# A change to a kernel

A Trainium2 kernel in raw Bass. Each change is traced through the code before it is run; then its result is given, and at the end why.

## The inputs

From the reference program:

~~~python
D_MODEL = 1024
BATCH = 1
SEQ = 1024
DEPTH = 2
GRID_W = 64
CTX_LEN = 256
EPS = 1e-6
NEG_INF = -1e30
HEAD_DIM = 64
N_Q_HEADS = (D_MODEL // 2) // HEAD_DIM
N_KV_HEADS = N_Q_HEADS // 4
Q_GROUP = N_Q_HEADS // N_KV_HEADS
WINDOW = 128
BLOCK = 128
ROPE_BASE = 10000.0
ATT_WIDTH = N_Q_HEADS * HEAD_DIM
KV_WIDTH = N_KV_HEADS * HEAD_DIM
GM_WIDTH = D_MODEL // 2
GM_GROUPS = 8
GM_GROUP_DIM = GM_WIDTH // GM_GROUPS
CHUNK = 128
Q_END = ATT_WIDTH
KV_END = Q_END + 2 * KV_WIDTH
IN_WIDTH = KV_END + 2 * GM_WIDTH
MIX_WIDTH = ATT_WIDTH + GM_WIDTH
POOL_SIZES = (2, 4, 8, 16)
POOL_GROUPS = len(POOL_SIZES)
POOL_GROUP_DIM = D_MODEL // POOL_GROUPS
D_FF_DENSE = 256 * ((8 * D_MODEL // 3 + 255) // 256)
N_EXPERTS = 8
TOP_K = 2
D_FF_EXPERT = 7 * D_MODEL // 2
N_EVEN = (DEPTH + 1) // 2
N_ODD = DEPTH // 2
kernel_name = "hybrid_window_gmlp_pool_moe_dit"
_drawn_inputs = setup_inputs
def setup_inputs(seed: int = 0) -> dict:
    key = jax.random.key(seed)
    ks = jax.random.split(key, 24)
    D = D_MODEL
    f32 = jnp.float32
    nrm = lambda k, shp, s: jax.random.normal(k, shp, f32) * s
    return {
        "x": nrm(ks[0], (BATCH, SEQ, D), 1.0),
        "c": nrm(ks[1], (BATCH, D), 1.0),
        "ctx": nrm(ks[2], (BATCH, CTX_LEN, D), 1.0),
        "c_ctx": nrm(ks[3], (D,), 1.0),
        "w_ada": nrm(ks[4], (DEPTH, D, 6 * D), D ** -0.5),
        "b_ada": nrm(ks[5], (DEPTH, 6 * D), 0.02),
        "w_in": nrm(ks[6], (N_EVEN, D, IN_WIDTH), D ** -0.5),
        "attn_sink": nrm(ks[7], (N_EVEN, N_Q_HEADS), 1.0),
        "gm_gain": 1.0 + nrm(ks[8], (N_EVEN, GM_WIDTH), 0.1),
        "gm_w_s": nrm(ks[9], (N_EVEN, GM_GROUPS, CHUNK, CHUNK), CHUNK ** -0.5),
        "gm_b_s": 1.0 + nrm(ks[10], (N_EVEN, GM_GROUPS, CHUNK), 0.1),
        "w_out": nrm(ks[11], (N_EVEN, MIX_WIDTH, D), MIX_WIDTH ** -0.5),
        "ffn_w_gate": nrm(ks[12], (N_EVEN, D, D_FF_DENSE), D ** -0.5),
        "ffn_w_up": nrm(ks[13], (N_EVEN, D, D_FF_DENSE), D ** -0.5),
        "ffn_w_down": nrm(ks[14], (N_EVEN, D_FF_DENSE, D), D_FF_DENSE ** -0.5),
        "pool_w": nrm(ks[15], (N_ODD, POOL_GROUPS, POOL_GROUP_DIM, POOL_GROUP_DIM), POOL_GROUP_DIM ** -0.5),
        "pool_scale": 1.0 + nrm(ks[16], (N_ODD, D), 0.1),
        "router_w": nrm(ks[17], (N_ODD, D, N_EXPERTS), D ** -0.5),
        "moe_w_gate": nrm(ks[18], (N_ODD, N_EXPERTS, D, D_FF_EXPERT), D ** -0.5),
        "moe_w_up": nrm(ks[19], (N_ODD, N_EXPERTS, D, D_FF_EXPERT), D ** -0.5),
        "moe_w_down": nrm(ks[20], (N_ODD, N_EXPERTS, D_FF_EXPERT, D), D_FF_EXPERT ** -0.5),
        "final_gain": 1.0 + nrm(ks[21], (D,), 0.1),
    }
def setup_inputs(seed=0):
    import zlib
    import numpy as np
    out = dict(_drawn_inputs(seed))
    spreads = {}
    factors = {'attn_sink': 31.127}
    for name, (base, spread) in spreads.items():
        noise = np.random.default_rng([zlib.crc32(name.encode()), seed]).standard_normal(out[name].shape)
        drawn = base * np.exp(spread * noise) if base else spread * noise
        out[name] = __import__('jax').numpy.asarray(drawn.astype(out[name].dtype))
    for name, factor in factors.items():
        out[name] = (out[name] * factor).astype(out[name].dtype)
    return out
~~~

## The kernel

This version passes the check below. Parts that the changes do not touch are left out, as marked.

~~~python
from contextlib import ExitStack
import numpy as np
import concourse.bass as bass
from concourse import mybir
P = 128
D = 1024
SEQ = 1024
CTX_LEN = 256
DEPTH = 2
GRID_W = 64
EPS = 1e-6
NEG_INF = -1e30
HEAD = 64
Q_HEADS = D // 2 // HEAD
# ... lines 15 to 23 left out
N_EXPERTS = 8
# ... lines 25 to 29 left out
KD = D // P
TX = SEQ // P
# ... lines 32 to 34 left out
TOKENS = 512
# ... lines 36 to 80 left out
    def sem(name):
        used.append(nc.alloc_semaphore(f"{phase}_{name}"))
        return used[-1]
    ctx.callback(clear)
    return sem
def modulation_phase(nc, mod, dram, keep, first_load):
    F, R = mybir.dt.float32, mybir.dt.float32r
    ACT, ALU = mybir.ActivationFunctionType, mybir.AluOpType
    ctx = ExitStack()
    with ctx:
        def sb(n, s, d=F):
            return ctx.enter_context(nc.sbuf_tensor(f"mod_{n}", s, d))
        def ps(n, s):
            bank = ctx.enter_context(nc.psum_tensor(f"mod_{n}_ps", [P, 512], F))
            if len(s) == 3:
                return bank[:, 0:s[1] * s[2]].rearrange("p (a b) -> p a b", a=s[1])
            return bank[:, 0:s[1]]
        sem = phase_semaphores(nc, ctx, "mod")
# ... lines 99 to 106 left out
        square = sb("square", [P, D])
# ... lines 108 to 114 left out
        turn_ps = [ps(f"turn{i}", [P, TOKENS]) for i in range(3)]
# ... lines 116 to 119 left out
        squared, rooted, inverted, normed, eps_ok = (sem(n) for n in ("squared", "rooted", "inverted", "normed", "eps_ok"))
        turned, whole, rounded, split = sem("turned"), sem("whole"), sem("rounded"), sem("split")
# ... lines 122 to 183 left out
        def _(act):
# ... lines 185 to 187 left out
            for g, (first, tiles, _) in enumerate(GROUPS):
# ... lines 189 to 194 left out
                act.activation(root[:, first:first + tiles], sums[:, first:first + tiles], ACT.Sqrt, scale=1.0 / D,
                               bias=eps[:, 0:1]).then_inc(rooted, 1)
            act.wait_ge(col_out, CHUNKS)
            i = 0
            for first, tiles, col in GROUPS:
                w = tiles * P
                for k in range(KD):
# ... lines 202 to 204 left out
                    act.activation(x_full[:, i % 2, 0:w], turn_ps[i % 3][:, 0:w], ACT.Identity,
                                   scale=keep["attn_cols"][:, col, k:k + 1], bias=keep["attn_cols"][:, col + 1, k:k + 1])\
# ... lines 207 to 256 left out
def projection_phase(nc, w_in, w_ada, dram, keep):
    F, R = mybir.dt.float32, mybir.dt.float32r
    ACT, ALU = mybir.ActivationFunctionType, mybir.AluOpType
    ctx = ExitStack()
    with ctx:
        def sb(n, s, d=F):
            return ctx.enter_context(nc.sbuf_tensor(f"proj_{n}", s, d))
        def ps(n, s):
            bank = ctx.enter_context(nc.psum_tensor(f"proj_{n}_ps", [P, 512], F))
            if len(s) == 3:
                return bank[:, 0:s[1] * s[2]].rearrange("p (a b) -> p a b", a=s[1])
            return bank[:, 0:s[1]]
        sem = phase_semaphores(nc, ctx, "proj")
        W = 256
# ... lines 271 to 280 left out
        square = sb("square", [P, W])
        out_ps = [ps(f"out{i}", [P, W]) for i in range(4)]
        turn_ps = [ps(f"turn{i}", [P, 4, P]) for i in range(2)]
# ... lines 284 to 290 left out
        rounded, split, mm, turned, turned_out, ready, chain, squared = (
# ... lines 292 to 322 left out
        def _(pe):
            def turn(u):
# ... lines 325 to 410 left out
            def link(ins):
                chain_n[0] += 1
                ins.then_inc(chain, 1)
                dve.wait_ge(chain, chain_n[0])
# ... lines 415 to 499 left out
def attention_phase(nc, sink, w_ada, b_ada, gm, dram, keep):
    F, R = mybir.dt.float32, mybir.dt.float32r
    ACT, ALU, AX = mybir.ActivationFunctionType, mybir.AluOpType, mybir.AxisListType
    ctx = ExitStack()
    with ctx:
        def sb(n, s, d=F):
            return ctx.enter_context(nc.sbuf_tensor(f"att_{n}", s, d))
        def ps(n, s):
            return ctx.enter_context(nc.psum_tensor(f"att_{n}_ps", s, F))
        sem = phase_semaphores(nc, ctx, "att")
# ... lines 510 to 531 left out
        turn_ps = ps("turn", [P, 1024])
        out_ps = [ps(f"out{i}", [P, 512]) for i in range(2)]
        ld, made, scored, chain, minus_ok, exp_ok = (sem(n) for n in ("ld", "made", "scored", "chain", "minus", "exp"))
        turned, copied, valued, scaled, inverse_ok, written = (
            sem(n) for n in ("turned", "copied", "valued", "scaled", "inverse_ok", "written"))
# ... lines 537 to 539 left out
        STEPS = [(n, h) for n in range(TX) for h in range(Q_HEADS)]
# ... lines 541 to 577 left out
        def _(pe):
# ... lines 579 to 596 left out
            def turn(s):
# ... lines 598 to 657 left out
            def link(ins):
                chain_n[0] += 1
                ins.then_inc(chain, 1)
                dve.wait_ge(chain, chain_n[0])
# ... lines 662 to 764 left out
def mixer_output_phase(nc, gm, ffn_w, dram, keep):
    F, R = mybir.dt.float32, mybir.dt.float32r
    ACT, ALU = mybir.ActivationFunctionType, mybir.AluOpType
    ctx = ExitStack()
    with ctx:
        def sb(n, s, d=F):
            return ctx.enter_context(nc.sbuf_tensor(f"mix_{n}", s, d))
        def ps(n, s):
            bank = ctx.enter_context(nc.psum_tensor(f"mix_{n}_ps", [P, 512], F))
            if len(s) == 3:
                return bank[:, 0:s[1] * s[2]].rearrange("p (a b) -> p a b", a=s[1])
            return bank[:, 0:s[1]]
        sem = phase_semaphores(nc, ctx, "mix")
# ... lines 778 to 785 left out
        bias, vec, w_s_t = keep["gm_bias"], keep["vec"], keep["w_s_t"]
# ... lines 787 to 794 left out
        x_norm = [keep["x_first"][:, t, :] for t in range(TILES_PASS)] + [x_late[i][:, :] for i in range(2)] * 2
# ... lines 796 to 798 left out
        turn_ps = [ps(f"turn{i}", [P, 4, P]) for i in range(2)]
        y_ps = [ps(f"y{i}", [P, 512]) for i in range(4)]
# ... lines 801 to 804 left out
        turned, cat_rounded, cat_split, y_mm, y_read, x_ok, squared, s_root, s_rstd, x_normed = (
            sem(n) for n in ("turned", "cat_rounded", "cat_split", "y_mm", "y_read", "x_ok", "squared", "s_root",
                             "s_rstd", "x_normed"))
        x_st = keep["x_st"]
        tok_turned, tok_whole, tok_rounded, tok_split = (sem(n) for n in ("tok_turned", "tok_whole", "tok_rounded", "tok_split"))
# ... lines 810 to 849 left out
        def _(pe):
# ... lines 851 to 863 left out
            def turn(t):
# ... lines 865 to 925 left out
        def _(act):
# ... lines 927 to 940 left out
            def norm(t):
                act.wait_ge(x_ok, t + 1)
                if t >= TILES_PASS + 2:
                    act.wait_ge(x_st[t % 2], stores(t - 2))
                act.activation(x_norm[t], x_new[t % 2][:, :], ACT.Square, accum_out=ssum[:, t:t + 1]).then_inc(squared, 1)
                act.wait_ge(squared, t + 1)
                act.activation(sroot[:, t:t + 1], ssum[:, t:t + 1], ACT.Sqrt, scale=1.0 / D, bias=eps[:, 0:1]).then_inc(s_root, 1)
                act.wait_ge(s_rstd, t + 1)
                act.activation(x_norm[t], x_new[t % 2][:, :], ACT.Copy, scale=srstd[:, t:t + 1]).then_inc(x_normed, 1)
            def ready_tokens(k):
                if k == 0:
                    act.wait_ge(col_ok, 1)
                act.wait_ge(tok_turned, k + 1)
                act.activation(ffn_x_raw[:, k, 1, :], tok_ps[k % 2][:, :], ACT.Identity, scale=ffn_cols[:, 0, k:k + 1],
                               bias=ffn_cols[:, 1, k:k + 1]).then_inc(tok_whole, 1)
                act.wait_ge(tok_whole, k + 1)
                act.activation(ffn_x[:, k, 0, :], ffn_x_raw[:, k, 1, :], ACT.Copy).then_inc(tok_rounded, 1)
# ... lines 958 to 960 left out
            for half in range(2):
                act.wait_ge(gate_mm, half + 1)
                act.activation(keep["gate0"][:, half * 512:(half + 1) * 512], gate_ps[half][:, :], ACT.Copy).then_inc(gate_ok, 1)
# ... lines 964 to 973 left out
        def _(dve):
            dve.memset(eps[:, :], EPS).then_inc(eps_ok, 1)
            def rest_w(b):
                k = slice(b * KB, (b + 1) * KB)
                dve.wait_ge(w_rounded, b + 1)
                dve.tensor_tensor(w_lo[:, k, :], w_raw[:, k, :], w_hi[:, k, :].bitcast(F), ALU.subtract).then_inc(w_split, 1)
# ... lines 980 to 984 left out
            def rest_half(t, half):
                dve.wait_ge(cat_rounded, 2 * t + half + 1)
                dve.tensor_tensor(cat_lo[t % 2][:, 4 * half:4 * half + 4, :], by_feature(t, half),
                                  cat_hi[t % 2][:, 4 * half:4 * half + 4, :].bitcast(F), ALU.subtract).then_inc(cat_split, 1)
# ... lines 989 to 1000 left out
            def add(t):
# ... lines 1002 to 1007 left out
                x.then_inc(y_read, 1)
                dve.wait_ge(y_read, t + 1)
                dve.wait_ge(x_ld[t % 2], 16 * (t // 2 + 1))
                dve.tensor_tensor(x_new[t % 2][:, :], gated[:, :], x_new[t % 2][:, :], ALU.add).then_inc(x_ok, 1)
            def norm(t):
                dve.wait_ge(s_root, t + 1)
                dve.reciprocal(srstd[:, t:t + 1], sroot[:, t:t + 1]).then_inc(s_rstd, 1)
            def split_tokens(k):
                dve.wait_ge(tok_rounded, k + 1)
                dve.tensor_tensor(ffn_x[:, k, 1, :], ffn_x_raw[:, k, 1, :], ffn_x[:, k, 0, :].bitcast(F), ALU.subtract)\
                   .then_inc(tok_split, 1)
# ... lines 1019 to 1033 left out
            for t in range(TX):
                if t + 1 < TX:
                    rest_cat(t + 1)
                for ks in TOKENS_AT.get(t, ()):
                    for k in ks:
                        split_tokens(k)
                if t == 0:
# ... lines 1041 to 1047 stand in the diff
    with ctx:
        def sb(n, s, d=F):
            return ctx.enter_context(nc.sbuf_tensor(f"pool_{n}", s, d))
        def ps(n, s):
            bank = ctx.enter_context(nc.psum_tensor(f"pool_{n}_ps", [P, 512], F))
            if len(s) == 3:
                return bank[:, 0:s[1] * s[2]].rearrange("p (a b) -> p a b", a=s[1])
            return bank[:, 0:s[1]]
        sem = phase_semaphores(nc, ctx, "pool")
# ... lines 1057 to 1060 left out
        band, edge, weights, x_norm = (keep[n] for n in ("pool_band", "pool_edge", "pool_weights", "xn_rows"))
        shift, scale, gate, scales = (sb(n, [P, D]) for n in ("shift", "scale", "gate", "scales"))
        x = keep["pool_x"]
        h = [keep["x_first"][:, i, :] for i in range(READY)]
        h_hi, h_lo = keep["pool_h_hi"], sb("h_lo", [P, TX, D], R)
        band_hi, band_lo = sb("band_hi", [P, G, 3, P], R), sb("band_lo", [P, G, 3, P], R)
        edge_hi = sb("edge_hi", [P, G, 2, P], R)
        scaled = sb("scaled", [P, D])
        square = [sb(f"square{i}", [P, D])[:, :] for i in range(2)]
        diff = [sb(f"diff{i}", [P, D]) for i in range(2)]
        diff_t = [sb(f"diff_t{i}", [P, KD, P]) for i in range(2)]
# ... lines 1072 to 1086 stand in the diff
        @block.sync
        def _(sp):
            for t in (*range(READY, TX), *range(READY)):
                sp.dma_start(x[:, t, :], dram["x2"][t * P:(t + 1) * P, :]).then_inc(x_ld[t], 16)
                if t == READY:
                    for i, to in enumerate((shift, scale)):
# ... lines 1093 to 1098 stand in the diff
                sp.dma_start(dram["xn"][t * P:(t + 1) * P, :], x_norm[:, t, :]).then_inc(x_st, 16)
        @block.tensor
        def _(pe):
# ... lines 1102 to 1121 left out
            def turn(t):
                for half in range(2):
# ... lines 1124 to 1129 left out
                    m.then_inc(turned, 1)
            def project(t):
                pe.wait_ge(turned_out, 2 * t + 2)
                if t >= 2:
                    pe.wait_ge(y_read, t - 1)
                for g in range(G):
                    bank = y_ps[2 * (t % 2) + g * GD // 512]
# ... lines 1137 to 1142 left out
            for t in range(TX):
                if t + 1 < TX:
                    difference(t + 1)
                turn(t)
# ... lines 1147 to 1152 stand in the diff
                i = which * TX + t
                n = t if which else t - READY
                if n:
                    act.wait_ge(squared[which], n)
                act.activation(square[which], x[:, t, :], ACT.Square, accum_out=sums[:, i:i + 1]).then_inc(squared[which], 1)
                act.wait_ge(squared[which], n + 1)
                act.activation(root[:, i:i + 1], sums[:, i:i + 1], ACT.Sqrt, scale=1.0 / D, bias=eps[:, 0:1]).then_inc(rooted[which], 1)
            def round_h(t):
                if t >= READY:
                    act.wait_ge(h_ok, t + 1 - READY)
                act.activation(h_hi[:, t, :], h[t % READY], ACT.Copy).then_inc(h_rounded, 1)
# ... lines 1164 to 1166 left out
            def copy(t):
                for half in range(2):
                    act.wait_ge(diffed, 2 * t + half + 1)
                    if t >= 2:
                        act.wait_ge(turned, 2 * (t - 1))
                    act.activation(diff[t % 2][:, half * 512:(half + 1) * 512], diff_ps[half][:, :], ACT.Copy)\
                       .then_inc(copied, 1)
            def copy_turned(t):
                for half in range(2):
                    act.wait_ge(turned, 2 * t + half + 1)
                    if t >= 2:
# ... lines 1178 to 1183 stand in the diff
                act.wait_ge(ready[1], t + 1)
                act.activation(x_norm[:, t, :], x[:, t, :], ACT.Copy, scale=rstd[:, TX + t:TX + t + 1]).then_inc(normed, 1)
            round_h(0)
            act.activation(band_hi[:, :, :, :], band[:, :, :, :], ACT.Copy).then_inc(tables_ok, 1)
            round_h(1)
            act.activation(edge_hi[:, :, :, :], edge[:, :, :, :], ACT.Copy).then_inc(tables_ok, 1)
# ... lines 1190 to 1194 left out
            for t in range(TX):
# ... lines 1196 to 1198 left out
                    round_h(t + LEAD - 1)
                if t + 1 < TX:
                    copy(t + 1)
# ... lines 1202 to 1209 stand in the diff
            def link(ins):
                chain_n[0] += 1
                ins.then_inc(chain, 1)
                dve.wait_ge(chain, chain_n[0])
            def norm(which, t):
                i = which * TX + t
                n = t if which else t - READY
                dve.wait_ge(rooted[which], n + 1)
                dve.reciprocal(rstd[:, i:i + 1], root[:, i:i + 1]).then_inc(ready[which], 1)
                dve.wait_ge(ready[which], n + 1)
            def modulate(t):
                norm(0, t)
                if t > READY:
                    dve.wait_ge(h_ok, t - READY)
# ... lines 1224 to 1226 left out
                dve.tensor_tensor(h[t % READY], scaled[:, :], shift[:, :], ALU.add).then_inc(h_ok, 1)
# ... lines 1228 to 1230 left out
            def split_h(t):
                dve.wait_ge(h_rounded, t + 1)
                dve.tensor_tensor(h_lo[:, t, :], h[t % READY], h_hi[:, t, :].bitcast(F), ALU.subtract).then_inc(h_split, 1)
# ... lines 1234 to 1244 left out
            link(dve.tensor_scalar(scale[:, :], scale[:, :], 1.0, None, ALU.add))
            modulate(READY)
            for t in range(TX):
# ... lines 1248 to 1251 left out
                if t + LEAD <= TX:
                    split_h(t + LEAD - 1)
                if t == 0:
# ... lines 1255 to 1260 stand in the diff
                for half in range(2):
                    cols = slice(half * 512, (half + 1) * 512)
                    m = dve.tensor_tensor(gated[:, cols], y_ps[2 * (t % 2) + half][:, :], scales[:, cols], ALU.mult)
                m.then_inc(y_read, 1)
# ... lines 1265 to 1274 stand in the diff
    with ctx:
        def sb(n, s, d=F):
            return ctx.enter_context(nc.sbuf_tensor(f"route_{n}", s, d))
        def ps(n, s):
            bank = ctx.enter_context(nc.psum_tensor(f"route_{n}_ps", [P, 512], F))
            if len(s) == 3:
                return bank[:, 0:s[1] * s[2]].rearrange("p (a b) -> p a b", a=s[1])
# ... lines 1282 to 1296 stand in the diff
        chosen = [sb(f"chosen{i}", [P, TX, E]) for i in range(TOP_K)]
        either = sb("either", [P, TX, E])
        ranks = sb("ranks", [P, TX, E])
        totals = sb("totals", [P, TX, E])
        running = sb("running", [P, TX + 1, E])
        small = {n: sb(n, [P, E]) for n in ("over", "passes", "any", "half", "room", "gap2")}
        ends = sb("ends", [P, E])
        starts = sb("starts", [P, E])
        slots = sb("slots", [P, TX, E])
        picked = sb("picked", [P, TX, E])
# ... lines 1307 to 1310 left out
        M = MAX_PASSES_PAD
        started, ended, here, part, counts = (sb(n, [P, M, E]) for n in ("started", "ended", "here", "part", "counts"))
        count, above, table_f = sb("count", [P, M]), sb("above", [P, M, len(WIDTHS)]), sb("table_f", [P, 2, M])
        width_of = sb("width_of", [P, len(WIDTHS)])
        half_of, halves = sb("half_of", [P, TOKENS // ROUND]), sb("halves", [P, E, TOKENS // ROUND])
# ... lines 1316 to 1318 left out
        upto, ended_by = sb("upto", [P, E, E]), sb("ended_by", [P, E, E])
        hot = sb("hot", [P, TOP_K * TX, LISTED_TILES])
        in_tile = sb("in_tile", [P, TOP_K * TX, 2, LISTED_TILES])
        above_lane = sb("above_lane", [P, TOP_K * TX])
# ... lines 1323 to 1343 stand in the diff
            sp.dma_start(pass_of[:, :], dram["count_up"][0:M].partition_broadcast(P)).then_inc(ld, 16)
            sp.dma_start(width_of[:, :], dram["width_starts"].partition_broadcast(P)).then_inc(ld, 16)
            sp.dma_start(half_of[:, :], dram["half_starts"].partition_broadcast(P)).then_inc(ld, 16)
            sp.dma_start(spare_starts[:, :], dram["spare_starts"].partition_broadcast(P)).then_inc(ld, 16)
            sp.dma_start(lanes[:, :], dram["lanes"].partition_broadcast(P)).then_inc(ld, 16)
            sp.dma_start(tile_starts[:, :], dram["tile_starts"].partition_broadcast(P)).then_inc(ld, 16)
            sp.wait_ge(keep["pool_stored"], 32 * TX)
        @block.gpsimd
        def _(pool):
# ... lines 1353 to 1382 stand in the diff
            pe.matmul(rank_ps[:, :], before[:, :], flat, start=True, stop=True)
            pe.matmul(total_ps[:, :], ones[:, :], flat, start=True, stop=True).then_inc(ranked, 1)
            pe.wait_ge(weighted, TOP_K * TX)
            for m in range(TOP_K * TX):
                if m % 4 == 0:
                    pe.wait_ge(placed, m // 4 + 1)
                last = pe.matmul(list_ps[:, 0:2 * LISTED_TILES], on_lane[:, m, :],
                                 in_tile[:, m, :, :].rearrange("p a l -> p (a l)"), start=(m == 0), stop=(m == TOP_K * TX - 1))
# ... lines 1391 to 1401 stand in the diff
            weight = keep["weight"][:, :, :].rearrange("p i t -> p (i t)")
            for m in range(TOP_K * TX):
                act.activation(in_tile[:, m, 1, :], hot[:, m, :], ACT.Copy, scale=weight[:, m:m + 1]).then_inc(weighted, 1)
        @block.vector
        def _(dve):
            chain_n = [0]
            def link(ins):
                chain_n[0] += 1
                ins.then_inc(chain, 1)
# ... lines 1411 to 1425 stand in the diff
            for t in range(TX):
# ... lines 1427 to 1432 stand in the diff
            link(m)
            dve.tensor_tensor(either[:, :, :], chosen[0][:, :, :], chosen[1][:, :, :], ALU.add).then_inc(either_ok, 1)
            dve.tensor_tensor(gap[:, :], best[:, :, 1], best[:, :, 0], ALU.subtract).then_inc(gap_ok, 1)
            dve.wait_ge(exp_ok, 1)
# ... lines 1437 to 1442 stand in the diff
            for t in range(TX):
                link(dve.tensor_tensor(running[:, t + 1, :], running[:, t, :], totals[:, t, :], ALU.add))
# ... lines 1445 to 1447 left out
            dve.tensor_scalar(small["over"][:, :], chose, float(TOKENS), None, ALU.is_gt)
            dve.tensor_tensor(halves[:, :, :], chose.unsqueeze(2).to_broadcast([P, E, TOKENS // ROUND]),
                              half_of[:, :].unsqueeze(1).to_broadcast([P, E, TOKENS // ROUND]), ALU.is_gt)
# ... lines 1451 to 1453 left out
            link(dve.tensor_scalar(small["gap2"][:, :], small["half"][:, :], float(-ROUND), float(TOKENS), ALU.mult, ALU.add))
            link(dve.tensor_tensor(small["gap2"][:, :], small["gap2"][:, :], small["over"][:, :], ALU.mult))
            link(dve.tensor_scalar(small["room"][:, :], small["gap2"][:, :], -1.0, float(TOKENS), ALU.mult, ALU.add))
            link(dve.tensor_tensor(ended_by[:, :, :], upto[:, :, :], small["passes"][:, :].unsqueeze(1).to_broadcast([P, E, E]),
# ... lines 1458 to 1473 left out
            dve.tensor_tensor(hot[:, :, :], tile_base[:, :].unsqueeze(2).to_broadcast([P, M2, L]),
                              tile_starts[:, 0:L].unsqueeze(1).to_broadcast([P, M2, L]), ALU.is_equal).then_inc(hot_ok, 1)
# ... lines 1476 to 1483 left out
            for m in range(0, M2, 4):
                dve.tensor_tensor(on_lane[:, m:m + 4, :], lane_no[:, m:m + 4].unsqueeze(2).to_broadcast([P, 4, P]),
                                  lanes[:, :].unsqueeze(1).to_broadcast([P, 4, P]), ALU.is_equal).then_inc(placed, 1)
# ... lines 1487 to 1505 left out
            dve.wait_ge(listed, 1)
# ... lines 1507 to 1509 left out
def output_phase(nc, keep, out):
    F, I = mybir.dt.float32, mybir.dt.int32
    ACT, ALU = mybir.ActivationFunctionType, mybir.AluOpType
    ctx = ExitStack()
    with ctx:
        def sb(n, s, d=F):
            return ctx.enter_context(nc.sbuf_tensor(f"out_{n}", s, d))
        sem = phase_semaphores(nc, ctx, "out")
        N = TILES_PASS
        gain = keep["out_gain"]
        square = [sb(f"square{i}", [P, D]) for i in range(2)]
# ... lines 1521 to 1527 left out
        def _(pool):
# ... lines 1529 to 1531 left out
            for t in range(N):
                pool.wait_ge(done, t + 1)
                pool.indirect_dma_start(whole, bass.IndirectOffsetOnAxis(ap=keep["row_now"][:, t:t + 1], axis=0), x[t], None,
                                        bounds_check=SEQ - 1, oob_is_err=False).then_inc(written, 16)
# ... lines 1536 to 1562 left out
def expert_mlp_phase(nc, name, shape, weights, columns, ident, rows_of, y_rows, table, aside=None, gate_row=None, results=None, y_out=None, x_rows=None, early=None, pooled=None, x2=None, pool_mod=None):
    F, R = mybir.dt.float32, mybir.dt.float32r
# ... lines 1565 to 1568 left out
    with ctx:
        def sb(n, s, d=F):
            return ctx.enter_context(nc.sbuf_tensor(f"{name}_{n}", s, d))
        def ps(n):
            return ctx.enter_context(nc.psum_tensor(f"{name}_{n}", [P, TOKENS], F))
# ... lines 1574 to 1576 left out
        sem = phase_semaphores(nc, ctx, name)
# ... lines 1578 to 1600 left out
        y_ps = [ps(f"y{i}") for i in range(4)]
# ... lines 1602 to 1605 left out
        if table is None:
            pool_x_ld, pool_mod_ld, pool_squared, pool_rooted, pool_ready, pool_scaled, pool_h = (
                sem(n) for n in ("pool_x_ld", "pool_mod_ld", "pool_sq", "pool_root", "pool_ready", "pool_scaled", "pool_h"))
            pool_h_in, pool_square, pool_shift, pool_scale = x_rows, y_out[:, 1, :], y_out[:, 2, :], y_out[:, 3, :]
# ... lines 1610 to 1702 left out
        def _(sp):
# ... lines 1704 to 1718 left out
            def expert_of(p):
# ... lines 1720 to 1967 left out
        def _(act):
# ... lines 1969 to 1998 left out
            def ready_tokens(p):
                act.wait_ge(u_done, p * C * FB + U0)
                act.wait_ge(h_split, p * C * FB + H0)
                for k in range(KD):
                    act.wait_ge(x_turned, p * KD + k + 1 + X0)
                    act.wait_ge(x_split, p * KD + k - 1 + 2)
                    act.activation(x_full[:, k % 2, :], x_ps[k % 4][:, :], ACT.Identity,
                                   scale=columns[:, 0, k:k + 1], bias=columns[:, 1, k:k + 1]).then_inc(x_whole, 1)
# ... lines 2007 to 2035 left out
            def one_pass(p, width, narrow, load_width):
# ... lines 2037 to 2058 left out
                def pooled_roots():
                    act.wait_ge(pool_squared, TILES_PASS)
                    act.wait_ge(pool_ready, 1)
                    act.activation(pooled["early_root"][:, :], pooled["early_sums"][:, :], ACT.Sqrt, scale=1.0 / D,
                                   bias=pooled["early_eps"][:, 0:1]).then_inc(pool_rooted, 1)
# ... lines 2064 to 2102 left out
        def _(dve):
# ... lines 2104 to 2161 left out
            def split_tokens(p, k):
                dve.wait_ge(x_rounded, p * KD + k + 1)
                dve.tensor_tensor(x[:, k, 1, :], x_full[:, k % 2, :], x[:, k, 0, :].bitcast(F),
                                  ALU.subtract).then_inc(x_split, 1)
# ... lines 2166 to 2296 left out
def backbone(nc, a, tables, out):
    F, R, I = mybir.dt.float32, mybir.dt.float32r, mybir.dt.int32
    dram = dict(tables)
    for name, shape, dtype in (("pool_mod", [4, D], F), ("x2", [SEQ, D], F), ("x3", [SEQ + TOKENS, D], F),
                               ("xn", [SEQ + TOKENS, D], F)):
        dram[name] = nc.dram_tensor(f"scratch_{name}", shape, dtype).ap()
    outer = ExitStack()
    with outer:
        outer.enter_context(nc.allow_non_contiguous_dma(reason="small vectors and tables, one number to a partition"))
        def sb(stack, n, s, d=F):
            return stack.enter_context(nc.sbuf_tensor(n, s, d))
        keep = {
            "ident": sb(outer, "ident", [P, P]),
            "ffn_cols": sb(outer, "ffn_cols", [P, 3, KD]),
            "moe_cols": sb(outer, "moe_cols", [P, 3, KD]),
            "weight": sb(outer, "weight", [P, TOP_K, TX]),
            "token_of": sb(outer, "token_of", [P, LISTED_TILES], I),
# ... lines 2314 to 2317 left out
            "tokens": sb(outer, "tokens", [P, TX], I),
# ... lines 2319 to 2326 left out
        with left:
            keep["attn_cols"] = left.enter_context(nc.sbuf_tensor("attn_cols", [P, 4, KD], F))
            keep["c_silu"] = left.enter_context(nc.sbuf_tensor("c_silu", [P, 2, KD], F))
            with right:
# ... lines 2331 to 2358 left out
                keep["ffn_first_raw"] = nc.alloc_sbuf_tensor_at("ffn_first_raw", [P, KD, 2, CHUNK_FF], F,
                                                                offset=keep["ffn_x_at"] + KD * 2 * TOKENS * 4)
# ... lines 2361 to 2379 left out
        pooling, wide = ExitStack(), D // groups
        with pooling:
# ... lines 2382 to 2384 left out
            keep["pool_stored"] = pooling.enter_context(nc.semaphore("pool_stored"))
            keep["early_eps"] = sb(pooling, "early_eps", [P, 1])
            for name in ("early_sums", "early_root", "early_rstd"):
                keep[name] = sb(pooling, name, [P, TILES_PASS])
            keep["pool_edge"] = sb(pooling, "pool_edge", [P, groups, 2, P])
            sb(pooling, "to_x_first", [P, (x_first_at - nc.sbuf_base) // 4])
            sb(pooling, "x_first_place", [P, TILES_PASS, D])
            for name, shape in (("pool_band", [P, groups, 3, P]),
                                ("pool_weights", [P, groups, wide // P, wide])):
                keep[name] = sb(pooling, name, shape)
            tables_aside = (
# ... lines 2396 to 2398 left out
                *((dram["xn"][SEQ + i * P:SEQ + (i + 1) * P, :].rearrange("p (k q) -> p k q", q=P),
                   keep["ident"][:, :].unsqueeze(1).to_broadcast([P, KD, P])) for i in range(TILES_PASS)))
# ... lines 2401 to 2411 stand in the diff
                pool.wait_ge(picked, p + 1)
            pool.sem_inc(gathered, 1)
            rows = bass.IndirectOffsetOnAxis(ap=keep["token_now"][:, t:t + 1], axis=0)
            return pool.indirect_dma_start(to, None, dram["xn"][0:SEQ, :], rows, bounds_check=SEQ - 1, oob_is_err=False)
        class results:
            weight_now = keep["weight_now"]
            spare_rows = [dram["x3"][SEQ + t:SEQ + t + 1, :] for t in range(TILES_PASS)]
# ... lines 2419 to 2430 left out
            def finish_rows(pool):
                ALU = mybir.AluOpType
                tiles, square, gain = keep["out_early"][:, 0:2, :], keep["out_early"][:, 2, :], keep["out_gain"]
                mean, guess, part = (keep["out_norm"][:, i * TX:(i + 1) * TX] for i in range(3))
                whole = out.rearrange("a (t p) d -> (a t) p d", p=P)
                chain_n = [0]
                def link(ins):
                    chain_n[0] += 1
                    ins.then_inc(keep["out_chain"], 1)
                    pool.wait_ge(keep["out_chain"], chain_n[0])
# ... lines 2441 to 2512 left out
~~~

## The check

Each version is built for the chip and then run in the instruction-level simulator with its race detector on. The run must end, and the outputs must be finite and agree with the reference within bounds. A version can fail by a data race, a semaphore race, a deadlock, NaN or inf, wrong values, a read of memory that it has not written, or a refusal by the build. The simulator fills memory that was never written with NaN and refuses most reads of bytes that still belong to an earlier tile.

## Change 1, to the kernel above

~~~diff
--- before.py
+++ after.py
@@ -1041,7 +1041,7 @@
                     dve.wait_ge(gate_ok, 2)
                 add(t)
                 norm(t)
-def pool_phase(nc, pool_scale, ident, dram, keep):
+def pool_phase(nc, pool_scale, router_w, ident, dram, keep):
     F, R = mybir.dt.float32, mybir.dt.float32r
     ACT, ALU = mybir.ActivationFunctionType, mybir.AluOpType
     ctx = ExitStack()
@@ -1072,15 +1072,32 @@
         gated = sb("gated", [P, D])
         sums, root, rstd = (sb(n, [P, 2 * TX]) for n in ("sums", "root", "rstd"))
         eps = sb("eps", [P, 1])
+        E = N_EXPERTS
+        router, router_scaled = sb("router", [P, KD, E]), sb("router_scaled", [P, KD, E])
+        router_parts = sb("router_parts", [P, KD, 2 * E], R)
+        offset = sb("offset", [P, E])
         diff_ps = [ps(f"diff{i}", [P, 512]) for i in range(2)]
         turn_ps = [ps(f"turn{i}", [P, 4, P]) for i in range(2)]
         y_ps = [ps(f"y{i}", [P, 512]) for i in range(4)]
+        STEPS = 2 * KD
+        shift_wide = scaled[:, :].rearrange("p (k q) -> p k q", k=KD)
+        logits_t = square[0][0:2 * E, :]
+        token_ps = [diff_ps[0][:, :], diff_ps[1][:, :], turn_ps[0].rearrange("p a b -> p (a b)")]
+        logit_t_ps = [turn_ps[1].rearrange("p a b -> p (a b)"), y_ps[0]]
+        logit_ps = y_ps[1][:, 0:TX * 2 * E].rearrange("p (t e) -> p t e", t=TX)
+        offset_ps = y_ps[1][:, TX * 2 * E:TX * 2 * E + E]
+        def token_part(part, i):
+            return h_lo[:, 4 * part + i // 2 % 4, (i % 2) * TOKENS:(i % 2 + 1) * TOKENS]
         turned, turned_out = sem("turned"), sem("turned_out")
         mod_ld, out_ld, added = (sem(n) for n in ("mod_ld", "out_ld", "added"))
         x_st = keep["pool_stored"]
         x_ld = [sem(f"x_ld{t}") for t in range(TX)]
         squared, rooted, ready = ([sem(f"{n}{i}") for i in range(2)] for n in ("squared", "rooted", "ready"))
         h_rounded, h_split, tables_ok, band_ok = sem("h_rounded"), sem("h_split"), sem("tables_ok"), sem("band_ok")
+        router_ld, router_ok, router_rounded, router_split, tok_turned, tok_rounded, tok_split = (
+            sem(n) for n in ("router_ld", "router_ok", "router_rounded", "router_split", "tok_turned", "tok_rounded", "tok_split"))
+        logit_t_mm, logit_t_out, logit_mm, offset_mm, logit_chain = (
+            sem(n) for n in ("logit_t_mm", "logit_t_out", "logit_mm", "offset_mm", "logit_chain"))
         chain, eps_ok, scaled_ok, h_ok, diffed, copied, y_mm, y_read, x_ok, normed = (
             sem(n) for n in ("chain", "eps_ok", "scaled_ok", "h_ok", "diffed", "copied", "y_mm", "y_read", "x_ok", "normed"))
         block = ctx.enter_context(nc.Block())
@@ -1093,6 +1110,7 @@
                         sp.dma_start(to[:, :], dram["pool_mod"][i, :].partition_broadcast(P)).then_inc(mod_ld, 16)
             sp.dma_start(gate[:, :], dram["pool_mod"][2, :].partition_broadcast(P)).then_inc(out_ld, 16)
             sp.dma_start(scales[:, :], pool_scale[0, :].partition_broadcast(P)).then_inc(out_ld, 16)
+            sp.dma_start(router[:, :, :], router_w.rearrange("a (k p) e -> p (a k) e", p=P)).then_inc(router_ld, 16)
             for t in range(TX):
                 sp.wait_ge(normed, t + 1)
                 sp.dma_start(dram["x3"][t * P:(t + 1) * P, :], x[:, t, :]).then_inc(x_st, 16)
@@ -1147,6 +1165,36 @@
                 if t:
                     project(t - 1)
             project(TX - 1)
+            def logits_of(i):
+                g, k = divmod(i, KD)
+                pe.wait_ge(tok_rounded, i + 1)
+                pe.matmul(logit_t_ps[g][0:2 * E, :], router_parts[:, k, :], token_part(0, i), start=(k == 0), stop=False)
+                pe.wait_ge(tok_split, i + 1)
+                m = pe.matmul(logit_t_ps[g][0:2 * E, :], router_parts[:, k, :], token_part(1, i), start=False, stop=(k == KD - 1))
+                if k == KD - 1:
+                    m.then_inc(logit_t_mm, 1)
+            pe.wait_ge(router_split, 1)
+            pe.wait_ge(y_read, TX - 1)
+            for i in range(STEPS):
+                g, k = divmod(i, KD)
+                if k == 0:
+                    pe.wait_ge(normed, 4 * g + 4)
+                if i >= 3:
+                    pe.wait_ge(tok_split, i - 2)
+                for t in range(4):
+                    m = pe.transpose(token_ps[i % 3][:, t * P:(t + 1) * P], x_norm[:, 4 * g + t, k * P:(k + 1) * P], ident[:, :])
+                m.then_inc(tok_turned, 1)
+                if i == 2:
+                    for j in range(KD):
+                        m = pe.matmul(offset_ps, shift_wide[:, j, :], router[:, j, :], start=(j == 0), stop=(j == KD - 1))
+                    m.then_inc(offset_mm, 1)
+                if i >= 1:
+                    logits_of(i - 1)
+            logits_of(STEPS - 1)
+            for t in range(TX):
+                pe.wait_ge(logit_t_out, t // 4 + 1)
+                m = pe.transpose(logit_ps[:, t, :], logits_t[:, t * P:(t + 1) * P], ident[0:2 * E, 0:2 * E])
+            m.then_inc(logit_mm, 1)
         @block.scalar
         def _(act):
             def sum_squares(which, t):
@@ -1178,6 +1226,9 @@
                         act.wait_ge(y_mm, t - 1)
                     act.activation(diff_t[t % 2][:, 4 * half:4 * half + 4, :], turn_ps[half][:, :, :], ACT.Copy)\
                        .then_inc(turned_out, 1)
+            def round_tokens(i):
+                act.wait_ge(tok_turned, i + 1)
+                act.activation(token_part(0, i), token_ps[i % 3], ACT.Copy).then_inc(tok_rounded, 1)
             def norm(t):
                 act.wait_ge(x_ok, t + 1)
                 sum_squares(1, t)
@@ -1202,8 +1253,15 @@
                 copy_turned(t)
                 if t >= 2:
                     norm(t - 2)
+                if t == 5:
+                    act.wait_ge(router_ok, 1)
+                    act.activation(router_parts[:, :, 0:E], router_scaled[:, :, :], ACT.Copy).then_inc(router_rounded, 1)
             norm(TX - 2)
+            for i in range(4):
+                round_tokens(i)
             norm(TX - 1)
+            for i in range(4, STEPS):
+                round_tokens(i)
         @block.vector
         def _(dve):
             chain_n = [0]
@@ -1255,6 +1313,8 @@
                     dve.wait_ge(out_ld, 32)
                 if t < READY:
                     dve.wait_ge(x_ld[t], 16)
+                if t == TX - 1:
+                    norm(1, t - 1)
                 dve.wait_ge(y_mm, t + 1)
                 if t:
                     dve.wait_ge(x_ok, t)
@@ -1265,10 +1325,40 @@
                 dve.wait_ge(y_read, t + 1)
                 link(dve.tensor_tensor(gated[:, :], gated[:, :], gate[:, :], ALU.mult))
                 dve.tensor_tensor(x[:, t, :], x[:, t, :], gated[:, :], ALU.add).then_inc(x_ok, 1)
-                if t:
+                if 0 < t < TX - 1:
                     norm(1, t - 1)
+                if t == 3:
+                    dve.wait_ge(router_ld, 16)
+                    dve.tensor_tensor(router_scaled[:, :, :], router[:, :, :], keep["moe_cols"][:, 0, :].unsqueeze(2).to_broadcast([P, KD, E]),
+                                      ALU.mult).then_inc(router_ok, 1)
+                    dve.tensor_copy(shift_wide, keep["moe_cols"][:, 1, :].unsqueeze(2).to_broadcast([P, KD, P]))
+                if t == 6:
+                    dve.wait_ge(router_rounded, 1)
+                    dve.tensor_tensor(router_parts[:, :, E:2 * E], router_scaled[:, :, :], router_parts[:, :, 0:E].bitcast(F),
+                                      ALU.subtract).then_inc(router_split, 1)
+            def split_tokens(i):
+                dve.wait_ge(tok_rounded, i + 1)
+                dve.tensor_tensor(token_part(1, i), token_ps[i % 3], token_part(0, i).bitcast(F), ALU.subtract).then_inc(tok_split, 1)
+            def logits_out(g):
+                dve.wait_ge(logit_t_mm, g + 1)
+                dve.tensor_copy(logits_t[:, g * TOKENS:(g + 1) * TOKENS], logit_t_ps[g][0:2 * E, :]).then_inc(logit_t_out, 1)
+            for i in range(4):
+                split_tokens(i)
             norm(1, TX - 1)
-def routing_phase(nc, router_w, dram, keep):
+            for i in range(4, STEPS):
+                split_tokens(i)
+                if i == KD + 1:
+                    dve.wait_ge(offset_mm, 1)
+                    dve.tensor_copy(offset[:, :], offset_ps).then_inc(logit_chain, 1)
+                    logits_out(0)
+            logits_out(1)
+            dve.wait_ge(logit_mm, 1)
+            dve.wait_ge(logit_chain, 1)
+            logits = keep["logits"][:, :, :]
+            dve.tensor_tensor(logits, logit_ps[:, :, 0:E], offset[:, :].unsqueeze(1).to_broadcast([P, TX, E]), ALU.add).then_inc(logit_chain, 1)
+            dve.wait_ge(logit_chain, 2)
+            dve.tensor_tensor(logits, logits, logit_ps[:, :, E:2 * E], ALU.add)
+def routing_phase(nc, dram, keep):
     F, I = mybir.dt.float32, mybir.dt.int32
     ACT, ALU, AX = mybir.ActivationFunctionType, mybir.AluOpType, mybir.AxisListType
     ctx = ExitStack()
@@ -1282,15 +1372,11 @@
             return bank[:, 0:s[1]]
         sem = phase_semaphores(nc, ctx, "route")
         E = N_EXPERTS
-        router = sb("router", [P, KD, E])
         before = sb("before", [P, P])
         ones = sb("ones", [P, P])
         expert_of = sb("expert_of", [P, E])
         pass_of = sb("pass_of", [P, MAX_PASSES_PAD])
-        logits_t = sb("logits_t", [E, SEQ])
-        x = keep["xn_rows"]
-        h = [sb(f"h{i}", [P, TOKENS]) for i in range(2 * KD)]
-        logits = sb("logits", [P, TX, E])
+        logits = keep["logits"]
         best = sb("best", [P, TX, E])
         best_at = sb("best_at", [P, TX, E], mybir.dt.uint32)
         best_f = sb("best_f", [P, TX, E])
@@ -1323,21 +1409,15 @@
         on_lane = sb("on_lane", [P, TOP_K * TX, P])
         lane_no = sb("lane_no", [P, TOP_K * TX])
         token_f = sb("token_f", [P, TX])
-        turn_ps = [ps(f"turn{i}", [P, TOKENS]) for i in range(3)]
-        logit_t_ps = [ps(f"logit_t{g}", [P, TOKENS]) for g in range(2)]
-        logit_ps = ps("logit", [P, TX, E])
+        list_ps = ps("list", [P, TOKENS])
         rank_ps = ps("rank", [P, TX * E])
         total_ps = ps("total", [P, TX * E])
-        list_ps = turn_ps[0]
-        ld, turned, h_ok, logit_mm, chain, exp_ok, either_ok, ranked, placed, listed = (
-            sem(n) for n in ("ld", "turned", "h_ok", "logit_mm", "chain", "exp_ok", "either_ok", "ranked",
-                             "placed", "listed"))
-        gap_ok, logit_t_mm, logit_t_out, router_ld = (sem(n) for n in ("gap_ok", "logit_t_mm", "logit_t_out", "router_ld"))
+        ld, chain, exp_ok, either_ok, ranked, placed, listed, gap_ok = (
+            sem(n) for n in ("ld", "chain", "exp_ok", "either_ok", "ranked", "placed", "listed", "gap_ok"))
         hot_ok, weighted = sem("hot_ok"), sem("weighted")
         block = ctx.enter_context(nc.Block())
         @block.sync
         def _(sp):
-            sp.dma_start(router[:, :, :], router_w.rearrange("a (k p) e -> p (a k) e", p=P)).then_inc(router_ld, 16)
             for to, name in ((before[:, :], "before"), (ones[:, :], "ones"), (keep["tokens"][:, :], "tokens")):
                 sp.dma_start(to, dram[name]).then_inc(ld, 16)
             sp.dma_start(expert_of[:, :], dram["count_up"][0:E].partition_broadcast(P)).then_inc(ld, 16)
@@ -1353,30 +1433,6 @@
             pool.memset(keep["moe_rows"][:, :, :], 0.0)
         @block.tensor
         def _(pe):
-            def logits_of(i):
-                g, k = divmod(i, KD)
-                if i == 0:
-                    pe.wait_ge(router_ld, 16)
-                pe.wait_ge(h_ok, i + 1)
-                m = pe.matmul(logit_t_ps[g][0:E, :], router[:, k, :], h[i][:, :], start=(k == 0), stop=(k == KD - 1))
-                if k == KD - 1:
-                    m.then_inc(logit_t_mm, 1)
-            for g in range(2):
-                for k in range(KD):
-                    i = g * KD + k
-                    if i >= 3:
-                        pe.wait_ge(h_ok, i - 2)
-                    for t in range(4):
-                        m = pe.transpose(turn_ps[i % 3][:, t * P:(t + 1) * P], x[:, 4 * g + t, k * P:(k + 1) * P],
-                                         keep["ident"][:, :])
-                    m.then_inc(turned, 1)
-                    if i >= 1:
-                        logits_of(i - 1)
-            logits_of(2 * KD - 1)
-            for t in range(TX):
-                pe.wait_ge(logit_t_out, t // 4 + 1)
-                m = pe.transpose(logit_ps[:, t, :], logits_t[:, t * P:(t + 1) * P], keep["ident"][0:E, 0:E])
-            m.then_inc(logit_mm, 1)
             pe.wait_ge(ld, 16 * 10)
             pe.wait_ge(either_ok, 1)
             flat = either[:, :, :].rearrange("p t e -> p (t e)")
@@ -1391,11 +1447,6 @@
             last.then_inc(listed, 1)
         @block.scalar
         def _(act):
-            for i in range(2 * KD):
-                k = i % KD
-                act.wait_ge(turned, i + 1)
-                act.activation(h[i][:, :], turn_ps[i % 3][:, :], ACT.Identity, scale=keep["moe_cols"][:, 0, k:k + 1],
-                               bias=keep["moe_cols"][:, 1, k:k + 1]).then_inc(h_ok, 1)
             act.wait_ge(gap_ok, 1)
             act.activation(gap_exp[:, :], gap[:, :], ACT.Exp).then_inc(exp_ok, 1)
             act.wait_ge(hot_ok, 1)
@@ -1411,15 +1462,6 @@
                 dve.wait_ge(chain, chain_n[0])
             def over_tiles(ap):
                 return ap.unsqueeze(1).to_broadcast([P, TX, E])
-            for g in range(2):
-                dve.wait_ge(logit_t_mm, g + 1)
-                dve.tensor_copy(logits_t[:, g * TOKENS:(g + 1) * TOKENS], logit_t_ps[g][0:E, :]).then_inc(logit_t_out, 1)
-            dve.wait_ge(ld, 16 * 10)
-            dve.tensor_copy(token_f[:, :], keep["tokens"][:, :])
-            dve.tensor_tensor(upto[:, :, :], expert_of[:, :].unsqueeze(2).to_broadcast([P, E, E]),
-                              expert_of[:, :].unsqueeze(1).to_broadcast([P, E, E]), ALU.is_ge)
-            dve.wait_ge(logit_mm, 1)
-            link(dve.tensor_copy(logits[:, :, :], logit_ps[:, :, :]))
             for t in range(TX):
                 m = dve.max(best[:, t, :], logits[:, t, :])
             link(m)
@@ -1427,6 +1469,7 @@
                 m = dve.max_index(best_at[:, t, :], best[:, t, :], logits[:, t, :])
             link(m)
             link(dve.tensor_copy(best_f[:, :, :], best_at[:, :, :]))
+            dve.wait_ge(ld, 16 * 10)
             for i in range(TOP_K):
                 m = dve.tensor_tensor(chosen[i][:, :, :], best_f[:, :, i:i + 1].to_broadcast([P, TX, E]),
                                       over_tiles(expert_of[:, :]), ALU.is_equal)
@@ -1437,6 +1480,9 @@
             link(dve.tensor_scalar(gap_1[:, :], gap_exp[:, :], 1.0, None, ALU.add))
             link(dve.reciprocal(keep["weight"][:, 0, :], gap_1[:, :]))
             dve.tensor_tensor(keep["weight"][:, 1, :], gap_exp[:, :], keep["weight"][:, 0, :], ALU.mult)
+            dve.tensor_copy(token_f[:, :], keep["tokens"][:, :])
+            dve.tensor_tensor(upto[:, :, :], expert_of[:, :].unsqueeze(2).to_broadcast([P, E, E]),
+                              expert_of[:, :].unsqueeze(1).to_broadcast([P, E, E]), ALU.is_ge)
             dve.wait_ge(ranked, 1)
             dve.tensor_copy(totals[:, :, :].rearrange("p t e -> p (t e)"), total_ps[:, :])
             link(dve.memset(running[:, 0, :], 0.0))
@@ -2401,11 +2447,12 @@
             expert_mlp_phase(nc, "ffn", (SEQ // TOKENS, FF_DENSE // CHUNK_FF), (a["ffn_w_gate"], a["ffn_w_up"], a["ffn_w_down"]),
                              keep["ffn_cols"], keep["ident"], token_tile, tile_rows(dram["x2"]), None, tables_aside,
                              y_out=keep["dense_rows"], x_rows=keep["x_first"], early=keep, pooled=keep, x2=dram["x2"], pool_mod=dram["pool_mod"])
+            keep["logits"] = sb(pooling, "logits", [P, TX, N_EXPERTS])
             keep["pool_h_hi"] = nc.alloc_sbuf_tensor_at("pool_h_hi", [P, TX, D], R, offset=nc.sbuf_base)
             keep["xn_rows"] = sb(pooling, "xn_rows", [P, TX, D])
             keep["pool_x"] = sb(pooling, "pool_x", [P, TX, D])
-            pool_phase(nc, a["pool_scale"], keep["ident"], dram, keep)
-            routing_phase(nc, a["router_w"], dram, keep)
+            pool_phase(nc, a["pool_scale"], a["router_w"], keep["ident"], dram, keep)
+            routing_phase(nc, dram, keep)
         def slot_tile(pool, p, t, to):
             if t == 0:
                 pool.tensor_copy(keep["token_now"][:, :], keep["token_of"][:, bass.ds(p * TILES_PASS, TILES_PASS)]).then_inc(picked, 1)
~~~

### Trace

1. Hunks in order.
   - `pool_phase` takes `router_w`.
   - New SBUF: `router`, `router_scaled`, `router_parts`, `offset`. New views: `shift_wide` over `scaled`, `logits_t` over `square[0]`, `token_part` over `h_lo`. PSUM views: `token_ps` (diff0, diff1, turn0), `logit_t_ps` (turn1, y0), `logit_ps` and `offset_ps` (y1). Twelve semaphores.
   - SP loads the router.
   - PE gets sixteen transpose/matmul steps, offset matmuls and eight final transposes.
   - ACT gets `round_tokens` and the router rounding at t == 5.
   - DVE gets an earlier `norm(1, 6)`, router work at t == 3 and 6, `split_tokens`, `logits_out` and two final adds.
   - Routing loses all of that and reads `keep["logits"]`; `token_f`, `upto` and the `ld` wait move.
   - `keep["logits"]` is allocated before `pool_h_hi`.

2. Algebra. The old h was scale·x + shift, multiplied by router. The new form is x·(scale·router) plus shift·router. The stationary `router_parts[:, k, :]` is [128, 16], the moving operand [128, 512], the output 16 rows. Rows 0-7 hold the high part and rows 8-15 the rest, each times token high plus token rest. The last two adds give `0:E` + offset + `E:2 * E`. `offset_ps` has `shift_wide[:, j, :]` as lhsT and `router[:, j, :]` as rhs, so [128, 8] with the same sum in every row. All four products are present, so precision stays close to fp32.

3. Router readiness. DVE at t=3 waits `router_ld` 16, a single DMA, and signals `router_ok`. ACT at t=5 waits 1 and rounds; DVE at t=6 waits `router_rounded` 1 and signals `router_split`; PE waits 1. The copy to `shift_wide` has no increment, but it precedes the `router_split` instruction on DVE, whose queue is strict FIFO, with semaphore waits between. The PE offset read is therefore behind it.

4. Is `scaled` free at t=3? `modulate` writes it. `modulate(READY)` is before the loop; the remaining calls and LEAD are in omitted lines. `split_h(t + LEAD - 1)` is printed. If an in-loop call serves tile t+LEAD, LEAD=4 ends the calls at t=3, before the new code; a smaller LEAD could clobber the copy. The printed lines do not decide this, and it stays a residual risk. DVE's earlier reads of `scaled` lie behind `y_read` and `chain` waits.

5. `norm(1, t - 1)` now runs at loop ends for t=1..6 (tiles 0..5), at the top of t=7 (tile 6), and tile 7 after four splits. ACT `norm(6)` waits `x_ok` 7, given at DVE t=6, and raises `rooted[1]` to 7; DVE at t=7 answers with `ready[1]` 7 before waiting `y_mm` 8. ACT can then enter `round_tokens(0)`. PE meanwhile finishes `project(7)`, which needs `turned_out` 16 from ACT's t=7 trip and `y_read` 6. No cycle.

6. Is there a deadlock in the token steps? PE i=0 needs `router_split` 1, `y_read` 7 and `normed` 4, all met. Steps 0 and 1 transpose freely, step 2 after `logits_of(0)`; i=3 waits `tok_split` 1. DVE finishes t=7, then splits 0..3 as ACT rounds 0..3. ACT `norm(7)` needs `x_ok` 8, already given, then `ready[1]` 8, which DVE gives after split 3. PE at i=5 waits `tok_rounded` 5 inside `logits_of(4)`; ACT reaches it after `norm(7)`. At i=8 `normed` 8 is met. The last wait, `tok_split` 16, comes from DVE's final trip. DVE's pause at i=9 needs `logit_t_mm` 1 from `logits_of(7)`, issued in PE step 8. The chain completes.

7. PSUM banks. Before i=0, diff0 and diff1 were read by ACT `copy(7)`; the following `turn(7)` and `project(7)` need that data, though the exact wait in `turn` is omitted. The turn banks are released by `turned_out` 16. Banks y0 and y1 serve even t; the last is t=6, released by `y_read` 7. Tile 7 uses y2 and y3, never reused here. PE step i waits `tok_split` i-2, so split(i-3) has left bank i%3. Split waits `tok_rounded`, so ACT and DVE never read one bank together. No collision.

8. Bank y1: the offset group's eight matmuls run back to back at i=2. The final transposes later write columns 0..127 there. DVE copies `offset_ps` before `logits_out(0)`, whose `logit_t_out` 1 releases the first transpose, so that read is past. The Trainium skill's PSUM page says `first_mm` clears bits across the bank, not data; no offset matmul follows. The group in turn1 has that bank to itself, and the one in y0 likewise.

9. `token_part` slots: 8 per part, 2 KiB each, index i mod 8. ACT round(8) overwrites slot 0 after `tok_turned` 9. Step 8's transposes follow `logits_of(6)`, hence `logits_of(0)`, and matmuls complete in program order by the TensorE page. DVE's reading of slot 0 finished by `tok_split` 6. DVE split(8) waits `tok_rounded` 9, which carries the same order. At i=0 every `difference` read of `h_lo` precedes `tok_turned` 1. At i=15 slot 7 is covered equally.

10. `logits_t` is rows 0..15 of `square[0]`, used by ACT only for `which` 0. Those squares precede `rooted[0]`, on which DVE waited in `norm(0, t)`. Columns 0..511 are written by `logits_out(0)`, the rest by `logits_out(1)`; transposes t=0..3 wait 1, t=4..7 wait 2. Input [16, 128] with `ident[0:16, 0:16]` gives [128, 16].

11. `pool_h_hi` shares its start with `xn_rows`. The logits allocation is made before `nc.sbuf_base` is taken, so both still coincide and logits lie outside them. No new reader of `h_hi` appears. Operands are legal: each DVE op has one PSUM input, GpSimd touches no PSUM, and the float32r matmul operands were written as float32r.

12. The last DVE add has no increment, and routing's first `dve.max` reads it in the next `Block`. `logit_chain` 2 protects the in-place operand. The phase boundary's barrier and `clear` are not printed; if it did not drain compute engines this would be a same-engine hazard. This can be neither confirmed nor followed to a failure.

13. Routing: `ld` gets 3 + 7 DMAs = 160, equal to `16 * 10`. `expert_of` is first used after the wait. `upto` and `token_f` are now written before `ranked`, and `upto` is read only after several links. `best` and `max_index` stay linked. `list_ps` has its own bank; the removed `logit_mm`, `turned` and `h_ok` have no printed waiter left.

14. `moe_cols` is read a phase earlier; its writer is omitted, but no printed pool-phase line writes it. Space grows by 256+256+512+32+256 = 1312 bytes a partition; the total cannot be formed.

15. Nothing printed fails. The riskiest new access is the reuse of `h_lo` slots and token banks, closed by `pe.wait_ge(tok_split, i - 2)` and `act.wait_ge(tok_turned, i + 1)`. Left open are the time of the last `modulate`, the block boundary after the last add, and space. A pass is expected.

Verdict before the run: it passes the check (chance of passing: 77 in 100).

### Result

The version passed the check.

## Why change 1 passed

A near version deadlocked:

~~~text
DeadlockException: Deadlock detected!
simulate(): machine quiescent with 42 timeline(s) still parked — deadlock:
  core 0 I-8905: parked on SemWait { wait: SyncWait { sync_type: semaphore, id: 157, ant_name: Some("pool_normed"), wait_mode: sem_ge_imm, wait_value: Some(3), wait_reg: None }, receive_overhead_ns: 0 }
  core 0 I-9175: parked on SemWait { wait: SyncWait { sync_type: semaphore, id: 153, ant_name: Some("pool_copied"), wait_mode: sem_ge_imm, wait_value: Some(12), wait_reg: None }, receive_overhead_ns: 29 }
~~~

From that version to this one:

~~~diff
--- before.py
+++ after.py
@@ -1254,5 +1254,5 @@
                 if t >= 2:
                     norm(t - 2)
-                if t == 3:
+                if t == 5:
                     act.wait_ge(router_ok, 1)
                     act.activation(router_parts[:, :, 0:E], router_scaled[:, :, :], ACT.Copy).then_inc(router_rounded, 1)
@@ -1333,5 +1333,5 @@
                                       ALU.mult).then_inc(router_ok, 1)
                     dve.tensor_copy(shift_wide, keep["moe_cols"][:, 1, :].unsqueeze(2).to_broadcast([P, KD, P]))
-                if t == 5:
+                if t == 6:
                     dve.wait_ge(router_rounded, 1)
                     dve.tensor_tensor(router_parts[:, :, E:2 * E], router_scaled[:, :, :], router_parts[:, :, 0:E].bitcast(F),
~~~

The place most easily broken is ACT's wait for the router. `router_ok` is raised at the end of DVE's trip t=3, after `norm(1, t - 1)`, here `norm(1, 2)`. That call waits `rooted[1]` 3, which ACT's `norm(2)` raises, and ACT runs `norm(t - 2)` with t=2+2 only in trip 4.

In the near version ACT waited `act.wait_ge(router_ok, 1)` at the end of trip 3, before `norm(2)`. DVE waited for ACT and ACT for DVE. The message fits. ACT had done only `norm(0)` and `norm(1)`, so `normed` stayed at 2 and SP's t=2 wait for 3 parked. ACT had copied up to tile 4, so `copied` stood at 10. The wait for 12 needs `copy(5)` from ACT's trip 4, and is likely PE's. The two excerpted lines do not show the ACT and DVE waits themselves; that pair comes from the code.

`if t == 5:` puts the wait after `norm(2)` and `norm(3)`, so `rooted[1]` 3 is already given and DVE reaches `router_ok`. Moving DVE's `router_rounded` wait from t=5 to t=6 is not what frees the cycle: ACT rounds at the end of trip 5 without needing DVE's `norm(1, 4)` (not run separately). The rule comes from the code: each engine meets its waits in program order.

The trace in hindsight. The forecast was right. Steps 5 and 6 decided it: they carried the tail handshakes and token steps through with correct counts.

The gap is step 3. It listed the `router_ok` and `router_rounded` waits in trips 3, 5 and 6, but never asked which `norm` ACT must finish before DVE can leave trip 3, and this is where the near version hung. Step 5's check for a cycle covered only the last trips.



Step 4 (LEAD and the last `modulate`), step 12 (block boundary) and step 14 (space) rested on left-out lines. The pass settles that the build finds space, and that for the simulator neither the copy into `scaled` nor the last add is a race. It says nothing of the chip there.

To carry over. When a two-way handoff is added inside pipelined loops on two engines, write for each trip what each engine has signalled before the new wait; here ACT's `norm(t - 2)` lags DVE's `norm(1, t - 1)` by one trip, so a wait for work at the end of DVE's trip 3 must come after ACT's `norm(2)` in trip 4.
